# A change to a kernel

A Trainium2 kernel in Tile for eight cores. Each change is traced through the code before it is run; then its result is given, and at the end why.

## The inputs

From the reference program:

~~~python
D_MODEL = 1024
BATCH = 1
SEQ = 256
DEPTH = 2
D_MIX = D_MODEL
HG_HEADS = 4
HG_WIDTH = D_MIX // 4
HG_HEAD_DIM = HG_WIDTH // HG_HEADS
HG_KEY_DIM = 64
HG_CHUNK = 16
LRU_WIDTH = D_MIX // 4
LRU_BLOCKS = 4
LRU_BLOCK_DIM = LRU_WIDTH // LRU_BLOCKS
CONV_WIDTH = 4
LRU_C = 8.0
DA_WIDTH = D_MIX - HG_WIDTH - LRU_WIDTH
DA_HEADS = 4
DA_HEAD_DIM = DA_WIDTH // (2 * DA_HEADS)
Q_BLOCK = 128
D_FF = 3584
N_EXPERTS = 8
TOP_K = 2
N_DENSE = (DEPTH + 1) // 2
N_MOE = DEPTH // 2
DN_ALPHA = (2.0 * DEPTH) ** 0.25
DN_BETA = (8.0 * DEPTH) ** -0.25
EPS = 1e-5
PROJ_SIZES = (HG_HEADS * HG_KEY_DIM, HG_HEADS * HG_KEY_DIM, HG_WIDTH, HG_WIDTH,
              LRU_WIDTH, LRU_WIDTH, DA_WIDTH, DA_WIDTH, DA_WIDTH)
PROJ_SPLITS = tuple(sum(PROJ_SIZES[:i + 1]) for i in range(len(PROJ_SIZES) - 1))
D_PROJ = sum(PROJ_SIZES)
kernel_name = 'hybrid_hgrn2_rglru_diffattn_moe_deepnorm'
~~~

The reference program's inputs, by name, type and shape, before any split over the cores:

~~~text
x: bfloat16 [1, 256, 1024]
w_in: bfloat16 [2, 1024, 3072]
w_out: bfloat16 [2, 1024, 1024]
hg_lb_logits: bfloat16 [2, 256]
hg_norm_g: bfloat16 [2, 256]
lru_conv_w: bfloat16 [2, 4, 256]
lru_conv_b: bfloat16 [2, 256]
lru_wa: bfloat16 [2, 4, 64, 64]
lru_ba: bfloat16 [2, 256]
lru_wx: bfloat16 [2, 4, 64, 64]
lru_bx: bfloat16 [2, 256]
lru_lambda: bfloat16 [2, 256]
da_lq1: bfloat16 [2, 64]
da_lk1: bfloat16 [2, 64]
da_lq2: bfloat16 [2, 64]
da_lk2: bfloat16 [2, 64]
da_norm_g: bfloat16 [2, 512]
ln1_g: bfloat16 [2, 1024]
ln1_b: bfloat16 [2, 1024]
ln2_g: bfloat16 [2, 1024]
ln2_b: bfloat16 [2, 1024]
ffn_wg: bfloat16 [1, 1024, 3584]
ffn_wu: bfloat16 [1, 1024, 3584]
ffn_wd: bfloat16 [1, 3584, 1024]
router_w: bfloat16 [1, 1024, 8]
moe_wg: bfloat16 [1, 8, 1024, 3584]
moe_wu: bfloat16 [1, 8, 1024, 3584]
moe_wd: bfloat16 [1, 8, 3584, 1024]
~~~

## The kernel

This version passes the check below. Parts that the changes do not touch are left out, as marked.

~~~python
import math
import ml_dtypes
import numpy as np
import concourse.bass as bass
from concourse import mybir
from concourse.dve_ops import TENSOR_MUL_SAT
BF = mybir.dt.bfloat16
F32 = mybir.dt.float32
ACT = mybir.ActivationFunctionType
ALU = mybir.AluOpType
AX = mybir.AxisListType
GROUPS = [list(range(8))]
ALPHA = float((2.0 * 2) ** 0.25)
EPS = 1e-5
EMAX = 2.0 ** 60
H4 = ("core_b", "hbm")
ALL8 = ("core_a", "core_b", "hbm")
def input_shard_spec():
    return {
        "hg_lb_logits": (None, H4),
        "hg_norm_g": (None, H4),
        "lru_conv_w": (None, None, H4),
# ... lines 23 to 36 left out
def _level_tables():
    u = np.arange(128)
    mats, masks = [], []
    for L in (64, 32, 16, 8, 4, 2, 1):
        A = np.zeros((128, 128), np.float32)
        M = np.zeros((128, 128), np.float32)
# ... lines 43 to 55 left out
def _const_tables():
    bf = ml_dtypes.bfloat16
    mats, masks, pre_q, pre_k = _level_tables()
    ident = np.eye(128, dtype=np.float32)
    upper = (np.arange(128)[:, None] < np.arange(128)[None, :]).astype(np.float32)
    iota = np.broadcast_to(np.arange(256, dtype=np.float32) - 256.0, (128, 256))
    q = np.arange(128)[:, None]
    k = np.arange(128)[None, :]
    causal = np.where(k <= q, 0.0, -1e30)
    keep = np.concatenate([ident, upper, iota, np.zeros((128, 128)), causal], axis=1)
    mix = np.concatenate(mats[:4] + [pre_k] + mats[4:] + [pre_q, masks[3], ident] + masks[4:], axis=1)
    return keep.astype(bf), mix.astype(bf)
def kernel(tc, ins, outs):
    nc = tc.nc
    out = outs[0]
    V, S, G, T = nc.vector, nc.scalar, nc.gpsimd, nc.tensor
    keep_np, mix_np = _const_tables()
    keep_d = nc.inline_tensor(keep_np, name="tbl_keep")
# ... lines 74 to 79 left out
    ET = mybir.EngineType
    SYNC = mybir.DependencyInfo(mybir.DependencyClass.Sync, mybir.DependencyReason.DATA)
    from contextlib import ExitStack
    st = ExitStack()
    with st:
# ... lines 85 to 90 left out
        def ps(shape, dtype=F32, name="ps"):
            return psum_box[0].tile(shape, dtype, tag="ps", name=name)
        BLK = 14336
        OFF_FG, OFF_FU, OFF_FD, OFF_WO, OFF_WI, OFF_TBL = 0, 7168, 14336, 22528, 30720, 43008
        dmas = []
        gate = [None]
        def load(dst, src, lag=None):
            d = nc.sync.dma_start(out=dst, in_=src)
            if gate[0] is not None:
                tc.add_manual_dep(d.ins, gate[0].ins.name, SYNC, reason="exchange before bulk loads")
                gate[0] = None
            if lag and len(dmas) >= lag:
                tc.add_manual_dep(d.ins, dmas[-lag].ins.name, SYNC, reason="bounded queue")
            dmas.append(d)
            return d
        def w_in_tile(l):
            return wts.tile([128, 8, 704], BF, name=f"w_in{l}", offset=OFF_WI)
        def w_in_load(w, l, which, lag=None):
            src = ins["w_in"][l].rearrange("(k p) c -> p k c", p=128)
            plan = {
                "A": (64, 256 + 64 * hh + 1792 * role + 64 * rh, 128),
                "B": (192, 512 + 64 * hh + 1024 * role + 64 * rh, 128),
                "C": (384, 64 * hh + 2560 * role + 64 * rh, 128),
                "D": (576, 768 + 64 * hh + 256 * role, 64),
                "E": (640, 1280 + 64 * hh, 64),
            }
            for c in which:
                dst, off, n = plan[c]
                load(w[:, :, dst:dst + n], src[:, :, bass.ds(off, n)], lag)
        def w_in_dup(w, eng, dsts=(0, 512, 320)):
            for dst in dsts:
                eng.tensor_copy(w[:, :, dst:dst + 64], w[:, :, dst + 64:dst + 128])
        def w_out_load(l, lag=None):
            w = wts.tile([128, 2, 1024], BF, name=f"w_out{l}", offset=OFF_WO + 4096 * l)
            src = ins["w_out"][l]
            load(w[:, 0, :], src[bass.ds(64 * hh + 512 * role + 64 * rh, 128), :], lag)
            load(w[:, 1, :], src[bass.ds(64 * hh + 256, 128), :], lag)
            return w
        xin = moew.tile([128, 2, 1024], BF, name="xin", offset=7 * BLK)
        com = cst.tile([128, 768], BF, name="com")
        S.dma_start(out=com[:, 0:128], in_=keep_d[:, 0:128])
        load(xin[:, 0, :], ins["x"][0, 0:128, :])
        load(xin[:, 1, :], ins["x"][0, 128:256, :])
        mixt = wts.tile([128, 1792], BF, name="mixt", offset=OFF_TBL)
        w_in = [w_in_tile(0), None]
        w_in_load(w_in[0], 0, "AB")
        w_in_load(w_in[0], 0, "DC")
        load(mixt[:, 0:1152], mix_d[:, 0:1152])
        w_in_load(w_in[0], 0, "E")
        load(com[:, 128:768], keep_d[:, 128:768])
        load(mixt[:, 1152:1792], mix_d[:, 1152:1792])
        w_out = [w_out_load(0)]
        ident = com[:, 0:128]
        upper = com[:, 128:256]
        iota = com[:, 256:512]
        maskz = com[:, 512:768]
        a_low = mixt[:, 0:512]
        a_up = [mixt[:, 512:1024], mixt[:, 640:1152]]
        masks = mixt[:, 1152:1792]
        ones64 = cst.tile([64, 64], BF, name="ones64")
        ones128 = cst.tile([128, 128], BF, name="ones128")
        ones1k = cst.tile([128, 128], BF, name="ones1k")
        onesb = cst.tile([128, 128], BF, name="onesb")
        zerob = cst.tile([128, 128], BF, name="zerob")
        onesf = cst.tile([128, 128], F32, name="onesf")
        epsc = cst.tile([128, 1], F32, name="epsc")
        rows = moew.tile([128, 128], BF, name="rows", offset=6 * BLK)
        rowl = moew.tile([128, 128], BF, name="rowl", offset=6 * BLK + 512)
# ... lines 159 to 167 left out
        lnq = cst.tile([128, 1], F32, name="lnq")
        V.memset(lnq[:], math.log(0.25))
        gwt = cst.tile([128, 2, 128], BF, name="gwt")
        V.memset(gwt[:], 0.0)
        gates_w = [gwt[:, l, :] for l in range(2)]
        lbl = moew.tile([128, 2, 64], BF, name="lbl", offset=6 * BLK + 256)
        rw = cst.tile([128, 8, 8], BF, name="rw")
# ... lines 175 to 191 left out
        ag = act.tile([128, 8, 256], BF, name="ag")
        agv = ag[:].rearrange("p s (k t) -> p s k t", k=8)
        x2 = act.tile([128, 2, 8, 128], BF, name="x2")
        psum_cm = tc.psum_pool(name="psA", bufs=8)
        psum_box[0] = psum_cm.__enter__()
        def warm(n):
            pw_ = ps([128, 256], name="warm")
            for _ in range(n):
                T.matmul(pw_[:], onesb[:], filler[:], start=True, stop=True)
        filler = cst.tile([128, 256], BF, name="filler")
        V.memset(filler[:], 0.0)
        warm(7)
        for h in range(2):
            for g in range(2):
                pt = ps([128, 4, 128], BF, name="xT")
                for j in range(4):
                    kt = g * 4 + j
                    T.transpose(pt[:, j, :], xin[:, h, kt * 128:(kt + 1) * 128], ident)
                if g == 0:
                    V.tensor_copy(x2[:, h, 0:4, :], pt[:])
                else:
                    S.copy(x2[:, h, 4:8, :], pt[:])
        def split():
            V.tensor_copy(x2[:, 0].rearrange("p k (s t) -> p k s t", s=4), agv[:, 0:4].rearrange("p s k t -> p k s t"))
            d1, s1 = x2[:, 1].rearrange("p k (s t) -> p k s t", s=4), agv[:, 4:8].rearrange("p s k t -> p k s t")
            S.copy(d1[:, 0:4], s1[:, 0:4])
            V.tensor_copy(d1[:, 4:8], s1[:, 4:8])
        xo = act.tile([128, 256], F32, name="xo")
        V.tensor_copy(xo[:].rearrange("p (a k t) -> p a k t", a=1, k=8), x2[:, bass.ds(role, 1), :, bass.ds(hh * 32, 32)])
        warm(12)
        cols = cst.tile([128, 48], F32, name="cols")
        lnc = cst.tile([128, 64], F32, name="lnc")
        prm = cst.tile([128, 16], F32, name="prm")
        tl = cst.tile([128, 8], F32, name="tl")
        lb = cst.tile([128, 64], F32, name="lb")
        lp = cst.tile([128, 4], F32, name="lp")
        wdiag = [cst.tile([128, 4, 128], BF, name=f"wdiag{l}") for l in range(2)]
        def col(i, p0=0, p1=128):
            return cols[p0:p1, i:i + 1]
        def conv_diag(l):
            for j in range(4):
                V.tensor_scalar(wdiag[l][:, j, :], ident, col(32 + 4 * l + j), None, ALU.mult)
        def param_cols():
            V.tensor_copy(rows[32:44, 64:128], rows[32:44, 0:64])
            prow = ps([128, 128], BF, name="prow")
            T.transpose(prow[:], rows[:], ident)
            V.tensor_copy(cols[:], prow[:, 0:48])
        def params_rest():
            for l in range(2):
                li = 0.8 - 0.6 * math.exp(-0.3 * l)
                V.tensor_tensor(prm[:, 8 + l:9 + l], tl[:, 6 + l:7 + l], tl[:, 4 + l:5 + l], ALU.subtract)
                V.tensor_scalar(prm[:, 8 + l:9 + l], prm[:, 8 + l:9 + l], -li, None, ALU.add)
                V.tensor_scalar(prm[:, 10 + l:11 + l], cols[:, 4 + l:5 + l], 1.0 - li, None, ALU.mult)
        def late_params():
            V.tensor_tensor(tl[:, 2:3], cols[:, 43:44], cols[:, 42:43], ALU.subtract)
            V.tensor_tensor(lb[:], lbl[:, 0, :], lbl[:, 1, :], ALU.subtract)
            S.activation(tl[:, 2:3], tl[:, 2:3], ACT.Exp)
            S.activation(lb[:], lb[:], ACT.Exp)
            V.tensor_scalar(tl[:, 2:3], tl[:, 2:3], EMAX, None, ALU.min)
            conv_diag(1)
            S.activation(tl[:, 2:3], tl[:, 2:3], ACT.Ln, bias=1.0)
            V.tensor_scalar(lb[:], lb[:], 1.0, EMAX, ALU.add, ALU.min)
            V.reciprocal(lb[:], lb[:])
            prow = ps([128, 128], BF, name="prow")
            T.transpose(prow[:], rowl[:], ident)
            V.tensor_copy(lnc[:], prow[:, 0:64])
            V.tensor_scalar(prm[:, 6:7], tl[:, 2:3], -1.0, None, ALU.mult)
        LAG = 4
        fgu = wts.tile([128, 8, 2, 448], BF, name="fgu", offset=OFF_FG)
        fgh = cst.tile([128, 8, 2, 64], BF, name="fgh")
        fwd = wts.tile([128, 4, 1024], BF, name="fwd", offset=OFF_FD)
        def load_ffn():
            for i, n in enumerate(("ffn_wg", "ffn_wu")):
                src = ins[n][0].rearrange("(k p) f -> p k f", p=128)
                for k2 in range(4):
                    load(fgu[:, 2 * k2:2 * k2 + 2, i, :], src[:, 2 * k2:2 * k2 + 2, :], LAG)
                G.tensor_copy(fgh[:, :, i, :], fgu[:, :, i, 0:64])
            src = ins["ffn_wd"][0]
            G.memset(fwd[0:64, 3, :], 0.0)
            load(fwd[64:128, 3, :], src[0:64, :], LAG)
            for c in range(3):
                load(fwd[:, c, :], src[64 + 128 * c:192 + 128 * c, :], LAG)
# ... lines 274 to 276 left out
        def block_tile(kind, e):
            b = place[kind, e]
            pool, off = (moew, BLK * b) if b < 8 else (wts, BLK * (b - 8))
            if kind == "d":
                t_ = pool.tile([128, 7, 1024], BF, name=f"m{kind}{e}", offset=off)
                src = ins["moe_wd"][0, e].rearrange("(c p) d -> p c d", p=128)
            else:
                t_ = pool.tile([128, 8, 896], BF, name=f"m{kind}{e}", offset=off)
                src = ins["moe_wg" if kind == "g" else "moe_wu"][0, e].rearrange("(k p) f -> p k f", p=128)
            mw[kind, e] = t_
            return t_, src
        def moe_chunks():
            for kind, e in (("g", 0), ("u", 0), ("g", 1), ("u", 1), ("d", 0), ("g", 2), ("u", 2), ("d", 1), ("g", 3), ("u", 3),
                            ("d", 2), ("d", 3)):
                t_, src = block_tile(kind, e)
                for c in range(t_.shape[1]):
                    load(t_[:, c, :], src[:, c, :], LAG)
                    yield kind, e
        chunks = moe_chunks()
        def pump(n):
            for _ in range(n):
                next(chunks)
        def exchange(dst, src, **how):
            with tc.collective(replica_groups=GROUPS, shared_outs=[dst], sems=2) as cc:
                r, mine = cc.sems
                inc = cc.remote_dma_broadcast_einops(dst, src, remote_sem=r, local_sem=mine, **how)
                gate[0] = cc.last_trigger
                cc.wait_inc(mine, nc.gpsimd.remote_dma_broadcast_local_sem_inc, acquire_for_writing=[src], block_collective=True)
                cc.wait_inc(r, inc, acquire=[dst])
        def a2a(dst, src):
            exchange(dst[:], src[:], rearrange="R p S c -> S p R c")
        def allgather(dst8, src):
            exchange(dst8, src, repeat="R p c -> S p R c")
        def new_psum(name, bufs=8):
            nonlocal psum_cm
            psum_cm.__exit__(None, None, None)
            psum_cm = tc.psum_pool(name=name, bufs=bufs)
            psum_box[0] = psum_cm.__enter__()
        def pack(send, quarter, src, eng):
            dst = send[:].rearrange("p s (k t) -> p k s t", k=8)[:, 2 * quarter:2 * quarter + 2, :, :]
            s_ = src.rearrange("p k (s t) -> p k s t", s=8)
            if eng == 0:
                V.tensor_copy(dst, s_)
            else:
                S.copy(dst, s_)
        def mixer(l, pool, send):
            W = w_in[l]
            f_ = [pool.tile([128, 256], F32, name=f"f{i}") for i in range(7)]
            b_ = [pool.tile([128, n], BF, name=f"b{i}") for i, n in enumerate((1024, 1024, 1024, 256, 264, 256, 256, 128, 512))]
            OT = pool.tile([128, 256], BF, name="OT")
            mx = pool.tile([128, 8], F32, name="mx")
            M = act.tile([128, 8, 256], BF, tag="recv", name="scr")[:].rearrange("p a b -> p (a b)")
            if l == 0:
                def mv(k):
                    return x2[:, :, k, :]
                def ov(ap):
                    return ap.rearrange("p (a t) -> p a t", a=2)
            else:
                def mv(k):
                    return agv[:, :, k, :]
                def ov(ap):
                    return ap.rearrange("p (a t) -> p a t", a=8)
            def proj(name, c0, n):
                p_ = ps([n, 256], name=name)
                for k in range(8):
                    T.matmul(ov(p_[:]), W[:, k, c0:c0 + n], mv(k), start=(k == 0), stop=(k == 7))
                return p_
            def tokens(name, cols_of):
                p_ = ps([128, 2, 128], name=name)
                for h in range(2):
                    for k in range(8):
                        rhs = cols_of(k)
                        o_ = p_[:, h, :] if len(rhs.shape) == 2 else p_[:, h, :].rearrange("p (a c) -> p a c", a=2)
                        T.matmul(o_, x2[:, h, k, :], rhs, start=(k == 0), stop=(k == 7))
                return p_
            def project_out(parts):
                for g in range(4):
                    p_ = ps([128, 2, 256], name="pwo")
                    for j in range(2):
                        d = (2 * g + j) * 128
                        for n, (w, o) in enumerate(parts):
                            T.matmul(p_[:, j, :], w[:, d:d + 128], o, start=(n == 0), stop=(n == len(parts) - 1))
                    pack(send, g, p_[:], g % 2)
            with tc.If(pid < 4) as arm:
                ek, e1, eq, eg, gt, rs = (f_[i] for i in range(6))
                E, QE, KE = ([b_[i][:, 512 * b:512 * b + 512].rearrange("p (s t) -> p s t", s=4) for b in range(2)] for i in range(3))
# ... lines 363 to 367 left out
                else:
                    S.preload_act_table_set("natural_log_exp_and_others")
                ptm = tokens("ptm", lambda k: W[:, k, 64:320].rearrange("p (a c) -> p a c", a=2)[:, :, 0:64])
                e1v = e1[:].rearrange("p (a h c) -> p a h c", a=2, h=2)
                S.activation(e1v[:, 0], ptm[:, :, 0:64], ACT.Exp, scale=-1.0)
                V.tensor_scalar(e1v[:, 0], e1v[:, 0], EMAX, None, ALU.min)
                pf = proj("pf", 0, 128)
                if l == 0:
                    S.activation(nl, e1v[:, 0], ACT.Ln, bias=1.0)
                else:
                    V.tensor_tensor(e1v[:, 1], e1v[:, 0], lb[:].unsqueeze(1).broadcast_to([128, 2, 64]), ALU.mult)
                    S.activation(e1[:], e1[:], ACT.Ln, bias=1.0)
                    V.tensor_tensor(nl, e1v[:, 0], e1v[:, 1], ALU.subtract)
                V.tensor_copy(vi, ptm[:, :, 64:128])
                S.activation(ek[:], pf[:], ACT.Exp)
                V.tensor_scalar(ek[:], ek[:], EMAX, None, ALU.min)
                if l == 0:
                    w_in_dup(W, V, (320,))
                else:
                    pg = proj("pg", 576, 64)
                pD = []
                for b in range(2):
                    p_ = ps([128, 512], name="pD")
                    T.matmul(p_[0:64, :], nl[:, b, :], a_low, start=True, stop=True)
                    T.matmul(p_[64:128, :], nl[:, b, :], a_up[b], start=True, stop=True)
                    pD.append(p_)
                pq = proj("pq", 320, 128)
                if l == 0:
                    pg = proj("pg", 576, 64)
                    param_cols()
                cmb = ps([128, 2, 128], name="cmb")
                T.matmul(cmb[:].rearrange("p a t -> p (a t)"), zerob[:], com[:, 0:256], start=True, stop=False)
                warm(8)
                S.activation(ek[:], ek[:], ACT.Ln, bias=1.0)
                if l == 0:
                    S.activation(kk[:], ek[:], ACT.Exp, scale=-1.0)
                else:
                    S.activation(kk[:], ek[:], ACT.Exp, scale=-1.0, bias=prm[:, 6:7])
                S.activation(E[0], pD[0][:].rearrange("p (s t) -> p s t", s=4), ACT.Exp, scale=-1.0)
                S.activation(eq[:], pq[:], ACT.Exp, scale=-1.0)
                V.tensor_scalar(eq[:], eq[:], EMAX, None, ALU.min)
                V.tensor_tensor(KE[0], kk[:, 0:128].unsqueeze(1).broadcast_to([128, 4, 128]), E[0], ALU.mult)
                S.activation(E[1], pD[1][:].rearrange("p (s t) -> p s t", s=4), ACT.Exp, scale=-1.0)
                S.activation(eq[:], eq[:], ACT.Ln, bias=1.0)
                S.activation(eq[:], eq[:], ACT.Exp, scale=-1.0)
                V.tensor_tensor(KE[1], kk[:, 128:256].unsqueeze(1).broadcast_to([128, 4, 128]), E[1], ALU.mult)
                V.tensor_tensor(qq[:], pq[:], eq[:], ALU.mult)
                V.tensor_tensor(QE[0], qq[:, 0:128].unsqueeze(1).broadcast_to([128, 4, 128]), E[0], ALU.mult)
                S.activation(eg[0:64, :], pg[:], ACT.Exp, scale=-1.0)
                V.tensor_tensor(QE[1], qq[:, 128:256].unsqueeze(1).broadcast_to([128, 4, 128]), E[1], ALU.mult)
                V.tensor_scalar(eg[0:64, :], eg[0:64, :], EMAX, None, ALU.min)
                S.activation(eg[0:64, :], eg[0:64, :], ACT.Ln, bias=1.0)
                S.activation(eg[0:64, :], eg[0:64, :], ACT.Exp, scale=-1.0)
                lv, low = [], ps([128, 2, 2, 128], name="low")
                for b in range(2):
                    s_ = ps([128, 4, 128], name="slv")
                    T.matmul(low[:, b, 0, :], KE[b][0:64, 3, :], QE[b][0:64, 3, :], start=True, stop=True)
                    T.matmul(low[:, b, 1, :], kk[0:64, 128 * b:128 * b + 128], qq[0:64, 128 * b:128 * b + 128], start=True, stop=True)
                    for j, L in enumerate((64, 32, 16)):
                        for u in range(0, 128, 2 * L):
                            T.matmul(cmb[u:u + L, b, u + L:u + 2 * L], KE[b][0:64, j, u:u + L], QE[b][0:64, j, u + L:u + 2 * L],
                                     start=False, stop=False)
                    if b == 1:
                        T.matmul(cmb[:].rearrange("p a t -> p (a t)"), zerob[0:64, :], com[0:64, 0:256], start=False, stop=True)
                    for j in range(3):
                        i = j + 1 - b
                        T.matmul(s_[:, j, :], KE[b][64:128, i, :], QE[b][64:128, i, :], start=True, stop=True)
                    if b == 1:
                        T.matmul(s_[:, 3, :], KE[0][64:128, 0, :], QE[1][64:128, 3, :], start=True, stop=True)
                    lv.append(s_)
                mk = masks.rearrange("p (s t) -> p s t", s=5)
# ... lines 439 to 446 left out
                V.scalar_tensor_tensor(gt[0:64, :], pg[:], col(6 + l, 0, 64), eg[0:64, :], ALU.mult, ALU.mult)
                po = ps([64, 2, 128], name="po")
                parts = [[(vi[:, b, :], Mb[b][:, j, :]) for j in range(5)] for b in range(2)]
                parts[1] += [(vi[:, 0, :], Mp[:])]
                for b in range(2):
                    parts[b] += [(vi[:, b, :], Mc[:, b, :])]
                    for n, (v_, m_) in enumerate(parts[b]):
                        T.matmul(po[:, b, :], v_, m_, start=(n == 0), stop=(n == len(parts[b]) - 1))
                pof = po[:].rearrange("p b t -> p (b t)")
                S.activation(sq[0:64, :], pof, ACT.Square)
                pm = ps([64, 256], name="pm")
                T.matmul(pm[:], ones64[:], sq[0:64, :], start=True, stop=True)
                warm(7)
                V.tensor_tensor(gt[0:64, :], pof, gt[0:64, :], ALU.mult)
                S.activation(rs[0:64, :], pm[:], ACT.Ln, bias=epsc[0:64, :])
                S.activation(rs[0:64, :], rs[0:64, :], ACT.Exp, scale=-0.5)
                V.tensor_tensor(OT[0:64, :], rs[0:64, :], gt[0:64, :], ALU.mult)
                project_out([(w_out[l][0:64, 0, :], OT[0:64, :])])
            with arm.Else():
                sg, aa, uu, ix, hs, gl, rd = f_
                pp, wt, vt, xp, xc, sd = b_[0], b_[2], b_[3], b_[4], b_[5], b_[6]
                qk, dgl = b_[1][:, 0:512], b_[1][:, 512:1024].rearrange("p (j t) -> p j t", j=4)
                OL = b_[2][:, 512:768]
                V.memset(OL[64:128, :], 0.0)
# ... lines 471 to 479 left out
                if l == 0:
                    param_cols()
                    conv_diag(0)
                    S.activation(tl[:, 0:2], cols[:, 2:4], ACT.Exp, scale=-1.0)
                    V.tensor_scalar(tl[:, 0:2], tl[:, 0:2], EMAX, None, ALU.min)
                    S.activation(tl[:, 0:2], tl[:, 0:2], ACT.Ln, bias=1.0)
                    S.preload_act_table_set("exp_and_others")
                sc = [ps([128, 384], name=f"sc{c}") for c in range(2)]
                def softmax(c):
                    for b, (a0, a1) in enumerate(((0, 128), (128, 384))):
                        S.activation(pp[:, 384 * c + a0:384 * c + a1], sc[c][:, a0:a1], ACT.Exp, scale=0.125,
                                     bias=mx[:, 2 * c + b:2 * c + b + 1], accum_out=mx[:, 4 + 2 * c + b:5 + 2 * c + b])
                for c in range(2):
                    r0, r1 = 64 * c, 64 * c + 64
                    T.matmul(sc[c][:, 0:128], ident, maskz[:, 128:256], start=True, stop=False)
                    T.matmul(sc[c][:, 0:128], qk[r0:r1, 0:128], qk[r0:r1, 256:384], start=False, stop=True)
                    T.matmul(sc[c][:, 128:384], ident, maskz, start=True, stop=False)
                    T.matmul(sc[c][:, 128:384], qk[r0:r1, 128:256], qk[r0:r1, 256:512], start=False, stop=True)
                    V.reduce_max(mx[:, 2 * c:2 * c + 1], sc[c][:, 0:128], axis=AX.X)
                    V.reduce_max(mx[:, 2 * c + 1:2 * c + 2], sc[c][:, 128:384], axis=AX.X)
                    V.tensor_scalar(mx[:, 2 * c:2 * c + 2], mx[:, 2 * c:2 * c + 2], -0.125, None, ALU.mult)
                    softmax(c)
                    if c == 0:
                        pc = ps([128, 256], name="pc")
                        for j in range(4):
                            T.matmul(pc[:], wdiag[l][:, j, :], xp[:, j + 1:j + 257], start=(j == 0), stop=(j == 3))
                        S.activation(xc[:], pc[:], ACT.Identity, bias=col(40 + l))
                        if l == 0:
                            V.tensor_scalar(prm[:, 0:2], cols[:, 0:2], 0.5, None, ALU.mult)
                            V.tensor_scalar(prm[:, 2:4], tl[:, 0:2], -4.0, None, ALU.mult)
                plg = proj("plg", 640, 64)
                S.activation(gl[0:64, :], plg[:], ACT.Square)
                pgt = ps([128, 256], name="pgt")
                T.matmul(pgt[:], gates_w[l], xc[:], start=True, stop=True)
                S.activation(sg[:], pgt[:], ACT.Tanh, scale=0.5, bias=prm[:, l:l + 1])
                V.tensor_scalar(gl[0:64, :], gl[0:64, :], 0.044715, 1.0, ALU.mult, ALU.add)
                V.tensor_tensor(gl[0:64, :], plg[:], gl[0:64, :], ALU.mult)
                pv = tokens("pv", lambda k: W[:, k, 384:512])
                if l == 0:
                    V.tensor_tensor(lp[:, 0:2], cols[:, 8:10], cols[:, 10:12], ALU.mult)
                    V.tensor_tensor(lp[:, 2:4], cols[:, 12:14], cols[:, 14:16], ALU.mult)
                    plam = ps([128, 4], name="plam")
                    T.matmul(plam[:], onesf[:], lp[:], start=True, stop=True)
                    S.activation(tl[:, 4:8], plam[:], ACT.Exp)
                    params_rest()
                warm(6)
                S.activation(aa[0:64, :], sg[0:64, :], ACT.Exp, scale=prm[0:64, 2 + l:3 + l], bias=prm[0:64, 2 + l:3 + l])
                S.activation(gl[0:64, :], gl[0:64, :], ACT.Tanh, scale=math.sqrt(2.0 / math.pi))
                V.tensor_tensor(uu[0:64, :], aa[0:64, :], aa[0:64, :], ALU.mult)
                V.tensor_scalar(uu[0:64, :], uu[0:64, :], 1.0, -1e-18, ALU.subtract, ALU.min)
                S.preload_act_table_set("natural_log_exp_and_others")
                V.tensor_copy(vt[:], pv[:].rearrange("p h c -> p (h c)"))
                V.reciprocal(mx[:, 4:8], mx[:, 4:8])
                for b in range(2):
                    V.tensor_scalar(dgl[:, b, :], ident, mx[:, 4 + b:5 + b], None, ALU.mult)
                    V.tensor_scalar(dgl[:, 2 + b, :], ident, mx[:, 6 + b:7 + b], prm[:, 8 + l:9 + l], ALU.mult, ALU.mult)
                S.activation(uu[0:64, :], uu[0:64, :], ACT.Ln, scale=-1.0)
                S.activation(uu[0:64, :], uu[0:64, :], ACT.Exp, scale=0.5, bias=lnq[0:64, :])
                pw = ps([128, 3, 128], name="pw")
                for j, b in enumerate((0, 1, 1)):
                    for c in range(2):
                        T.matmul(pw[:, j, :], pp[:, 384 * c + 128 * j:384 * c + 128 * j + 128], dgl[:, 2 * c + b, :],
                                 start=(c == 0), stop=(c == 1))
                warm(3)
                V.scalar_tensor_tensor(ix[0:64, :], sg[64:128, :], 1.0, xc[64:128, :], ALU.add, ALU.mult)
                V.tensor_copy(wt[:, 0:384], pw[:].rearrange("p j t -> p (j t)"))
                po = ps([128, 2, 128], name="po")
                T.matmul(po[:, 0, :], vt[:, 0:128], wt[:, 0:128], start=True, stop=True)
                T.matmul(po[:, 1, :], vt[:, 0:128], wt[:, 128:256], start=True, stop=False)
                T.matmul(po[:, 1, :], vt[:, 128:256], wt[:, 256:384], start=False, stop=True)
                warm(4)
                pof = po[:].rearrange("p b t -> p (b t)")
                V.scalar_tensor_tensor(gl[0:64, :], gl[0:64, :], 1.0, plg[:], ALU.add, ALU.mult)
                V.tensor_tensor(uu[0:64, :], uu[0:64, :], ix[0:64, :], ALU.mult)
                S.activation(sd[:], pof, ACT.Square)
                pm = ps([128, 256], name="pm")
                T.matmul(pm[:], ones128[:], sd[:], start=True, stop=True)
                warm(7)
                V.tensor_tensor_scan(hs[0:64, :], aa[0:64, :], uu[0:64, :], 0.0, ALU.mult, ALU.add)
                S.activation(rd[:], pm[:], ACT.Ln, bias=epsc[:])
                S.activation(rd[:], rd[:], ACT.Exp, scale=-0.5)
                V.tensor_tensor(OL[0:64, :], hs[0:64, :], gl[0:64, :], ALU.mult)
                V.scalar_tensor_tensor(OT[:], pof, prm[:, 10 + l:11 + l], rd[:], ALU.mult, ALU.mult)
                project_out([(w_out[l][:, 0, :], OT[:]), (w_out[l][:, 1, :], OL)])
        def reduce_ln(send, n, l, xo, loads=None, last=False):
            recv = act.tile([128, 8, 256], BF, tag="recv", name="recv")
            xh = act.tile([128, 256], BF, tag="xh", name="xh")
            xl = act.tile([128, 256], BF, tag="xl", name="xl")
            V.tensor_scalar(xh[:], xo[:], ALPHA, None, ALU.mult)
            V.scalar_tensor_tensor(xl[:], xo[:], ALPHA, xh[:], ALU.mult, ALU.subtract)
            a2a(recv, send)
            if loads:
                loads()
            halves = [ps([128, 128], name=f"pr{i}") for i in range(2)]
            for i, p_ in enumerate(halves):
                T.matmul(p_[:], ident, xh[:, 128 * i:128 * i + 128], start=True, stop=False)
                T.matmul(p_[:], ident, xl[:, 128 * i:128 * i + 128], start=False, stop=False)
            warm(20)
            for i, p_ in enumerate(halves):
                for r in range(8):
                    T.matmul(p_[:], ident, recv[:, r, 128 * i:128 * i + 128], start=False, stop=(r == 7))
            pv = [p_[:].rearrange("p (k t) -> p k t", k=4) for p_ in halves]
            yb = act.tile([128, 8, 2, 32], BF, tag="yb", name="yb")
            V.tensor_copy(yb[:, 0:4, 0, :], pv[0])
            V.tensor_tensor(yb[:, 0:4, 1, :], yb[:, 0:4, 0, :], yb[:, 0:4, 0, :], ALU.mult)
            S.copy(yb[:, 4:8, 0, :], pv[1])
            S.activation(yb[:, 4:8, 1, :], pv[1], ACT.Square)
            y = act.tile([128, 256], F32, tag="y", bufs=2, name="y")
            y3 = y[:].rearrange("p (k t) -> p k t", k=8)
            pst = ps([128, 64], name="pst")
            for k in range(8):
                T.matmul(pst[:], ones1k[:], yb[:, k, :, :].rearrange("p a t -> p (a t)"), start=(k == 0), stop=(k == 7))
            if not last:
                warm(26)
            mean = act.tile([128, 32], F32, tag="mean", bufs=2, name="mean")
            m2 = act.tile([128, 32], F32, tag="m2", bufs=2, name="m2")
            V.tensor_copy(mean[:], pst[:, 0:32])
            V.tensor_tensor(m2[:], mean[:], mean[:], ALU.mult)
            V.tensor_tensor(m2[:], pst[:, 32:64], m2[:], ALU.subtract)
            V.tensor_scalar(m2[:], m2[:], 0.0, None, ALU.max)
            for i in range(2):
                V.tensor_tensor(y3[:, 4 * i:4 * i + 4, :], pv[i], mean[:].unsqueeze(1).broadcast_to([128, 4, 32]), ALU.subtract)
            S.activation(m2[:], m2[:], ACT.Ln, bias=epsc[:])
            prs = ps([128, 32], name="prs")
            S.activation(prs[:], m2[:], ACT.Exp, scale=-0.5)
            gi = 32 * (n - 1) + 8 * l
            bi = gi + 16
            gb = lnc[:, gi:gi + 8].unsqueeze(2).broadcast_to([128, 8, 32])
            bb = lnc[:, bi:bi + 8].unsqueeze(2).broadcast_to([128, 8, 32])
            V.tensor_tensor(y3, y3, gb, ALU.mult)
            V.tensor_tensor(y3, y3, prs[:].unsqueeze(1).broadcast_to([128, 8, 32]), ALU.mult)
            xn = act.tile([128, 256], BF, tag="xn", bufs=2, name="xn")
            V.tensor_tensor(xn[:].rearrange("p (k t) -> p k t", k=8), y3, bb, ALU.add)
            if not last:
                V.tensor_tensor(y3, y3, bb, ALU.add)
            return xn, y
        def ffn(pool, send):
            def tile7(out_, w):
                for k in range(8):
                    T.matmul(out_.rearrange("p (s t) -> p s t", s=8), w(k), agv[:, :, k, :], start=(k == 0), stop=(k == 7))
            h_ = [pool.tile([128, 256], BF, name=f"fh{c}") for c in range(4)]
            e = [pool.tile([128, 256], F32, name=f"fe{c}") for c in range(4)]
            V.memset(h_[3][0:64, :], 0.0)
            gu = ps([128, 256], name="gu")
            tile7(gu[:], lambda k: fgh[:, k].rearrange("p a c -> p (a c)"))
            S.activation(e[3][64:128, :], gu[0:64, :], ACT.Silu)
            V.tensor_tensor(h_[3][64:128, :], gu[64:128, :], e[3][64:128, :], ALU.mult)
            for c in range(3):
                gu = ps([128, 2, 256], name="gu")
                for i in range(2):
                    tile7(gu[:, i, :], lambda k: fgu[:, k, i, 64 + 128 * c:192 + 128 * c])
                S.activation(e[c][:], gu[:, 0, :], ACT.Silu)
                V.tensor_tensor(h_[c][:], gu[:, 1, :], e[c][:], ALU.mult)
            S.preload_act_table_set("natural_log_exp_and_others")
            for g in range(4):
                pdn = ps([128, 2, 256], name="pdn")
                for j in range(2):
                    d = (2 * g + j) * 128
                    for n, c in enumerate((3, 0, 1, 2)):
                        T.matmul(pdn[:, j, :], fwd[:, c, d:d + 128], h_[c][:], start=(n == 0), stop=(n == 3))
                pack(send, g, pdn[:], g % 2)
        def new_send():
            return act.tile([128, 8, 256], BF, tag="send", name="send")
        load_ffn()
        pump(6)
        send = new_send()
        with tc.sbuf_pool(name="mx0", bufs=1) as pool:
            mixer(0, pool, send)
        late_params()
        w_in[1] = w_in_tile(1)
        xn, xo = reduce_ln(send, 1, 0, xo, lambda: pump(6))
        S.preload_act_table_set("silu_and_others")
        allgather(ag[:], xn[:])
        w_in_load(w_in[1], 1, "ABCDE", LAG)
        w_out.append(w_out_load(1, LAG))
        pump(9)
        send = new_send()
        with tc.sbuf_pool(name="ffn", bufs=1) as pool:
            ffn(pool, send)
        xn, xo = reduce_ln(send, 2, 0, xo, lambda: pump(6))
        allgather(ag[:], xn[:])
        S.preload_act_table_set("exp_and_others")
        w_in_dup(w_in[1], V)
        split()
        pump(20)
        send = new_send()
        with tc.sbuf_pool(name="mx1", bufs=1) as pool:
            mixer(1, pool, send)
        xn, xo = reduce_ln(send, 1, 1, xo, lambda: pump(7))
        allgather(ag[:], xn[:])
        pump(85 - 54)
        split()
        new_psum("psM", 4)
        with tc.sbuf_pool(name="moe", bufs=1) as pool, tc.psum_pool(name="psAcc", bufs=1) as psacc:
            plg = ps([128, 2, 8], name="plg")
            for h in range(2):
                for k in range(8):
                    T.matmul(plg[:, h, :], x2[:, h, k, :], rw[:, k, :], start=(k == 0), stop=(k == 7))
            xt = act.tile([128, 2, 1024], BF, tag="recv", name="xt")
            m8 = pool.tile([128, 2, 8], F32, name="m8")
# ... lines 680 to 682 left out
            selb = pool.tile([128, 2, 4], BF, name="selb")
            V.tensor_tensor(selb[:], mine, m8[:, :, 1:2].broadcast_to([128, 2, 4]), ALU.is_ge)
            lo = pool.tile([128, 2, 5], F32, name="lo")
# ... lines 686 to 701 left out
            cnt = pool.tile([128, 4], mybir.dt.int32, name="cnt")
            V.tensor_scalar(cnt[:], ppos[:, 2, :], 1.0, None, ALU.max)
            pos = pool.tile([128, 2, 4], F32, name="pos")
# ... lines 705 to 708 left out
            def load_count(eng, out_, e, pats):
                r_ = eng.value_load(cnt[0:1, e:e + 1], min_val=1, max_val=256)
                regs_ = [eng.shape_register(len(pats) * e + i) for i in range(len(pats))]
                eng.move_shape(regs_, [[f(r_) for f in pat] for _, pat in pats])
                for (key, _), s_ in zip(pats, regs_):
                    out_[key, e] = s_
            def one(r_):
                return (1, r_)
            def full(n):
                return lambda r_: (1, (r_ - 1) // 128 * (n - 1) + 1)
            def count(e):
                load_count(T, rT, e, (("n", [one]), ("n2", [full(256)]), ("nt", [full(128)])))
                load_count(S, rS, e, (("pair", [lambda r_: (256, 2), one]), ("pad", [lambda r_: (264, 2), one]), ("one", [one])))
                load_count(V, rV, e, (("pair", [lambda r_: (256, 2), one]), ("pad", [lambda r_: (264, 2), one]), ("one", [one]),
                                      ("nt", [lambda r_: (128, 4), full(128)])))
            def shp(ap, r):
                return ap.shape_from_register(r)
            Ps = {}
            def onehot(e):
                Ps[e] = pool.tile([128, 2, 256], BF, tag="P", bufs=2, name="P")
                for h in range(2):
                    V.tensor_scalar(Ps[e][:, h, :], iota, pos[:, h, e:e + 1], None, ALU.is_equal)
            onehot(0)
            acc = [psacc.tile([128, 2, 256], F32, name=f"acc{g}") for g in range(4)]
# ... lines 733 to 735 left out
            cw = pool.tile([128, 2, 1], F32, name="cw")
# ... lines 737 to 739 left out
            cwb = pool.tile([128, 2, 4, 2], BF, name="cwb")
            V.tensor_copy(cwb[:, :, :, 0], lo[:, :, 0:4])
            V.tensor_tensor(cwb[:, :, :, 1], lo[:, :, 0:4], cwb[:, :, :, 0], ALU.subtract)
            cws = pool.tile([128, 4, 2], F32, name="cws")
            PT = pool.tile([128, 4, 2, 256], BF, name="PT")
            yT = x2[:].rearrange("p a k t -> p (a k t)").rearrange("p (d s) -> p d s", d=8)
            ysl = ag[:].rearrange("p a b -> p (a b)").rearrange("p (s d) -> p s d", s=2)
            xgs = [act.tile([128, 8, 256], BF, tag="send", name="xgA"), wts.tile([128, 8, 256], BF, name="xgB", offset=OFF_TBL)]
            hm = [pool.tile([128, 7, 256], BF, name=f"hm{i}") for i in range(2)]
            def gather(e):
                P = Ps[e]
# ... lines 751 to 776 left out
            def up_gate(e):
                wg_, wu_, xg, h_ = mw["g", e], mw["u", e], xgs[e % 2], hm[e % 2]
                for c in range(4):
# ... lines 780 to 788 left out
                    sl = pool.tile([128, 2, 264], F32, tag="sl", bufs=2, name="sl")
# ... lines 790 to 825 left out
            def scatter(e):
                for g in range(4):
                    for j in range(2):
                        d = 128 * (2 * g + j)
                        T.matmul(acc[g][:, j, :], ysl[:, 0, d:d + 128], PT[:, e, 0, :], start=False, stop=False)
                        T.matmul(shp(acc[g][:, j, :], rT["n2", e]), ysl[:, 1, d:d + 128], shp(PT[:, e, 1, :], rT["n2", e]),
                                 start=False, stop=(e == 3 and j == 1))
# ... lines 833 to 858 left out
        fin = moew.tile([32, 1024], BF, name="fin", offset=BLK)
# ... lines 860 to 867 left out
        res = moew.tile([32, 8, 1024], BF, name="res", offset=2 * BLK)
# ... lines 869 to 872 left out
~~~

## The check

Each version is built for the chip and then run in the instruction-level simulator with its race detector on. The run must end, and the outputs must be finite and agree with the reference within bounds. A version can fail by a data race, a semaphore race, a deadlock, NaN or inf, wrong values, a read of memory that it has not written, or a refusal by the build. The simulator fills memory that was never written with NaN and refuses most reads of bytes that still belong to an earlier tile. Tile gives a tile its slot at its first write; tiles of one tag take their slots in the order in which the code first writes them, while other ready work may be reordered; a deadlock over slots is found when the kernel is built.

## Change 1, to the kernel above

~~~diff
--- before.py
+++ after.py
@@ -135,9 +135,9 @@
         w_in = [w_in_tile(0), None]
         w_in_load(w_in[0], 0, "AB")
         w_in_load(w_in[0], 0, "DC")
+        load(com[:, 128:768], keep_d[:, 128:768])
         load(mixt[:, 0:1152], mix_d[:, 0:1152])
         w_in_load(w_in[0], 0, "E")
-        load(com[:, 128:768], keep_d[:, 128:768])
         load(mixt[:, 1152:1792], mix_d[:, 1152:1792])
         w_out = [w_out_load(0)]
         ident = com[:, 0:128]
@@ -234,7 +234,9 @@
         def param_cols():
             V.tensor_copy(rows[32:44, 64:128], rows[32:44, 0:64])
             prow = ps([128, 128], BF, name="prow")
+            warm(5)
             T.transpose(prow[:], rows[:], ident)
+            warm(8)
             V.tensor_copy(cols[:], prow[:, 0:48])
         def params_rest():
             for l in range(2):
@@ -397,7 +399,7 @@
                     param_cols()
                 cmb = ps([128, 2, 128], name="cmb")
                 T.matmul(cmb[:].rearrange("p a t -> p (a t)"), zerob[:], com[:, 0:256], start=True, stop=False)
-                warm(8)
+                warm(18)
                 S.activation(ek[:], ek[:], ACT.Ln, bias=1.0)
                 if l == 0:
                     S.activation(kk[:], ek[:], ACT.Exp, scale=-1.0)
@@ -452,11 +454,12 @@
                     parts[b] += [(vi[:, b, :], Mc[:, b, :])]
                     for n, (v_, m_) in enumerate(parts[b]):
                         T.matmul(po[:, b, :], v_, m_, start=(n == 0), stop=(n == len(parts[b]) - 1))
+                    warm(3)
                 pof = po[:].rearrange("p b t -> p (b t)")
                 S.activation(sq[0:64, :], pof, ACT.Square)
                 pm = ps([64, 256], name="pm")
                 T.matmul(pm[:], ones64[:], sq[0:64, :], start=True, stop=True)
-                warm(7)
+                warm(9)
                 V.tensor_tensor(gt[0:64, :], pof, gt[0:64, :], ALU.mult)
                 S.activation(rs[0:64, :], pm[:], ACT.Ln, bias=epsc[0:64, :])
                 S.activation(rs[0:64, :], rs[0:64, :], ACT.Exp, scale=-0.5)
@@ -489,6 +492,14 @@
                     for b, (a0, a1) in enumerate(((0, 128), (128, 384))):
                         S.activation(pp[:, 384 * c + a0:384 * c + a1], sc[c][:, a0:a1], ACT.Exp, scale=0.125,
                                      bias=mx[:, 2 * c + b:2 * c + b + 1], accum_out=mx[:, 4 + 2 * c + b:5 + 2 * c + b])
+                def normalizer(c):
+                    V.reciprocal(mx[:, 4 + 2 * c:6 + 2 * c], mx[:, 4 + 2 * c:6 + 2 * c])
+                    for b in range(2):
+                        rc = mx[:, 4 + 2 * c + b:5 + 2 * c + b]
+                        if c == 0:
+                            V.tensor_scalar(dgl[:, b, :], ident, rc, None, ALU.mult)
+                        else:
+                            V.tensor_scalar(dgl[:, 2 + b, :], ident, rc, prm[:, 8 + l:9 + l], ALU.mult, ALU.mult)
                 for c in range(2):
                     r0, r1 = 64 * c, 64 * c + 64
                     T.matmul(sc[c][:, 0:128], ident, maskz[:, 128:256], start=True, stop=False)
@@ -498,6 +509,8 @@
                     V.reduce_max(mx[:, 2 * c:2 * c + 1], sc[c][:, 0:128], axis=AX.X)
                     V.reduce_max(mx[:, 2 * c + 1:2 * c + 2], sc[c][:, 128:384], axis=AX.X)
                     V.tensor_scalar(mx[:, 2 * c:2 * c + 2], mx[:, 2 * c:2 * c + 2], -0.125, None, ALU.mult)
+                    if c == 1:
+                        normalizer(0)
                     softmax(c)
                     if c == 0:
                         pc = ps([128, 256], name="pc")
@@ -507,54 +520,52 @@
                         if l == 0:
                             V.tensor_scalar(prm[:, 0:2], cols[:, 0:2], 0.5, None, ALU.mult)
                             V.tensor_scalar(prm[:, 2:4], tl[:, 0:2], -4.0, None, ALU.mult)
+                if l == 0:
+                    V.tensor_tensor(lp[:, 0:2], cols[:, 8:10], cols[:, 10:12], ALU.mult)
+                    V.tensor_tensor(lp[:, 2:4], cols[:, 12:14], cols[:, 14:16], ALU.mult)
                 plg = proj("plg", 640, 64)
                 S.activation(gl[0:64, :], plg[:], ACT.Square)
                 pgt = ps([128, 256], name="pgt")
                 T.matmul(pgt[:], gates_w[l], xc[:], start=True, stop=True)
                 S.activation(sg[:], pgt[:], ACT.Tanh, scale=0.5, bias=prm[:, l:l + 1])
-                V.tensor_scalar(gl[0:64, :], gl[0:64, :], 0.044715, 1.0, ALU.mult, ALU.add)
-                V.tensor_tensor(gl[0:64, :], plg[:], gl[0:64, :], ALU.mult)
-                pv = tokens("pv", lambda k: W[:, k, 384:512])
                 if l == 0:
-                    V.tensor_tensor(lp[:, 0:2], cols[:, 8:10], cols[:, 10:12], ALU.mult)
-                    V.tensor_tensor(lp[:, 2:4], cols[:, 12:14], cols[:, 14:16], ALU.mult)
                     plam = ps([128, 4], name="plam")
                     T.matmul(plam[:], onesf[:], lp[:], start=True, stop=True)
                     S.activation(tl[:, 4:8], plam[:], ACT.Exp)
                     params_rest()
-                warm(6)
+                pv = tokens("pv", lambda k: W[:, k, 384:512])
+                normalizer(1)
+                V.tensor_scalar(gl[0:64, :], gl[0:64, :], 0.044715, 1.0, ALU.mult, ALU.add)
+                V.tensor_tensor(gl[0:64, :], plg[:], gl[0:64, :], ALU.mult)
+                V.tensor_copy(vt[:], pv[:].rearrange("p h c -> p (h c)"))
+                warm(4)
+                pw = ps([128, 3, 128], name="pw")
+                for j, b in enumerate((0, 1, 1)):
+                    for c in range(2):
+                        T.matmul(pw[:, j, :], pp[:, 384 * c + 128 * j:384 * c + 128 * j + 128], dgl[:, 2 * c + b, :],
+                                 start=(c == 0), stop=(c == 1))
+                warm(4)
+                V.tensor_copy(wt[:, 0:384], pw[:].rearrange("p j t -> p (j t)"))
+                po = ps([128, 2, 128], name="po")
+                T.matmul(po[:, 0, :], vt[:, 0:128], wt[:, 0:128], start=True, stop=True)
+                T.matmul(po[:, 1, :], vt[:, 0:128], wt[:, 128:256], start=True, stop=False)
+                T.matmul(po[:, 1, :], vt[:, 128:256], wt[:, 256:384], start=False, stop=True)
+                warm(5)
+                pof = po[:].rearrange("p b t -> p (b t)")
                 S.activation(aa[0:64, :], sg[0:64, :], ACT.Exp, scale=prm[0:64, 2 + l:3 + l], bias=prm[0:64, 2 + l:3 + l])
                 S.activation(gl[0:64, :], gl[0:64, :], ACT.Tanh, scale=math.sqrt(2.0 / math.pi))
                 V.tensor_tensor(uu[0:64, :], aa[0:64, :], aa[0:64, :], ALU.mult)
                 V.tensor_scalar(uu[0:64, :], uu[0:64, :], 1.0, -1e-18, ALU.subtract, ALU.min)
                 S.preload_act_table_set("natural_log_exp_and_others")
-                V.tensor_copy(vt[:], pv[:].rearrange("p h c -> p (h c)"))
-                V.reciprocal(mx[:, 4:8], mx[:, 4:8])
-                for b in range(2):
-                    V.tensor_scalar(dgl[:, b, :], ident, mx[:, 4 + b:5 + b], None, ALU.mult)
-                    V.tensor_scalar(dgl[:, 2 + b, :], ident, mx[:, 6 + b:7 + b], prm[:, 8 + l:9 + l], ALU.mult, ALU.mult)
+                V.scalar_tensor_tensor(ix[0:64, :], sg[64:128, :], 1.0, xc[64:128, :], ALU.add, ALU.mult)
+                V.scalar_tensor_tensor(gl[0:64, :], gl[0:64, :], 1.0, plg[:], ALU.add, ALU.mult)
+                S.activation(sd[:], pof, ACT.Square)
                 S.activation(uu[0:64, :], uu[0:64, :], ACT.Ln, scale=-1.0)
                 S.activation(uu[0:64, :], uu[0:64, :], ACT.Exp, scale=0.5, bias=lnq[0:64, :])
-                pw = ps([128, 3, 128], name="pw")
-                for j, b in enumerate((0, 1, 1)):
-                    for c in range(2):
-                        T.matmul(pw[:, j, :], pp[:, 384 * c + 128 * j:384 * c + 128 * j + 128], dgl[:, 2 * c + b, :],
-                                 start=(c == 0), stop=(c == 1))
-                warm(3)
-                V.scalar_tensor_tensor(ix[0:64, :], sg[64:128, :], 1.0, xc[64:128, :], ALU.add, ALU.mult)
-                V.tensor_copy(wt[:, 0:384], pw[:].rearrange("p j t -> p (j t)"))
-                po = ps([128, 2, 128], name="po")
-                T.matmul(po[:, 0, :], vt[:, 0:128], wt[:, 0:128], start=True, stop=True)
-                T.matmul(po[:, 1, :], vt[:, 0:128], wt[:, 128:256], start=True, stop=False)
-                T.matmul(po[:, 1, :], vt[:, 128:256], wt[:, 256:384], start=False, stop=True)
-                warm(4)
-                pof = po[:].rearrange("p b t -> p (b t)")
-                V.scalar_tensor_tensor(gl[0:64, :], gl[0:64, :], 1.0, plg[:], ALU.add, ALU.mult)
                 V.tensor_tensor(uu[0:64, :], uu[0:64, :], ix[0:64, :], ALU.mult)
-                S.activation(sd[:], pof, ACT.Square)
                 pm = ps([128, 256], name="pm")
                 T.matmul(pm[:], ones128[:], sd[:], start=True, stop=True)
-                warm(7)
+                warm(12)
                 V.tensor_tensor_scan(hs[0:64, :], aa[0:64, :], uu[0:64, :], 0.0, ALU.mult, ALU.add)
                 S.activation(rd[:], pm[:], ACT.Ln, bias=epsc[:])
                 S.activation(rd[:], rd[:], ACT.Exp, scale=-0.5)
@@ -568,13 +579,14 @@
             V.tensor_scalar(xh[:], xo[:], ALPHA, None, ALU.mult)
             V.scalar_tensor_tensor(xl[:], xo[:], ALPHA, xh[:], ALU.mult, ALU.subtract)
             a2a(recv, send)
+            warm(20)
             if loads:
                 loads()
             halves = [ps([128, 128], name=f"pr{i}") for i in range(2)]
             for i, p_ in enumerate(halves):
                 T.matmul(p_[:], ident, xh[:, 128 * i:128 * i + 128], start=True, stop=False)
                 T.matmul(p_[:], ident, xl[:, 128 * i:128 * i + 128], start=False, stop=False)
-            warm(20)
+            warm(3)
             for i, p_ in enumerate(halves):
                 for r in range(8):
                     T.matmul(p_[:], ident, recv[:, r, 128 * i:128 * i + 128], start=False, stop=(r == 7))
@@ -590,15 +602,17 @@
             for k in range(8):
                 T.matmul(pst[:], ones1k[:], yb[:, k, :, :].rearrange("p a t -> p (a t)"), start=(k == 0), stop=(k == 7))
             if not last:
-                warm(26)
+                warm(38)
+            m2 = act.tile([128, 32], F32, tag="m2", bufs=2, name="m2")
             mean = act.tile([128, 32], F32, tag="mean", bufs=2, name="mean")
-            m2 = act.tile([128, 32], F32, tag="m2", bufs=2, name="m2")
+            def centred(i):
+                V.tensor_tensor(y3[:, 4 * i:4 * i + 4, :], pv[i], mean[:].unsqueeze(1).broadcast_to([128, 4, 32]), ALU.subtract)
             V.tensor_copy(mean[:], pst[:, 0:32])
             V.tensor_tensor(m2[:], mean[:], mean[:], ALU.mult)
+            centred(0)
             V.tensor_tensor(m2[:], pst[:, 32:64], m2[:], ALU.subtract)
+            centred(1)
             V.tensor_scalar(m2[:], m2[:], 0.0, None, ALU.max)
-            for i in range(2):
-                V.tensor_tensor(y3[:, 4 * i:4 * i + 4, :], pv[i], mean[:].unsqueeze(1).broadcast_to([128, 4, 32]), ALU.subtract)
             S.activation(m2[:], m2[:], ACT.Ln, bias=epsc[:])
             prs = ps([128, 32], name="prs")
             S.activation(prs[:], m2[:], ACT.Exp, scale=-0.5)
@@ -645,9 +659,11 @@
         send = new_send()
         with tc.sbuf_pool(name="mx0", bufs=1) as pool:
             mixer(0, pool, send)
-        late_params()
         w_in[1] = w_in_tile(1)
-        xn, xo = reduce_ln(send, 1, 0, xo, lambda: pump(6))
+        def first_window():
+            pump(6)
+            late_params()
+        xn, xo = reduce_ln(send, 1, 0, xo, first_window)
         S.preload_act_table_set("silu_and_others")
         allgather(ag[:], xn[:])
         w_in_load(w_in[1], 1, "ABCDE", LAG)
~~~

### Trace

1. Hunks in order.
 - The load of `com[:, 128:768]` moves before the `mixt` load.
 - `param_cols` gains `warm(5)` and `warm(8)` around its transpose (PSUM tag `ps`, 8 bufs).
 - In the If arm, `warm(8)` becomes 18 after `cmb`, `warm(3)` enters the `po` loop, and 7 becomes 9.
 - In the Else arm, `normalizer(c)` splits the reciprocal of `mx[:, 4:8]` and the four `dgl` writes. `lp`, `plam`, `pv`, `pw` and `po` move, and so do the `vt`, `wt`, `ix`, `gl`, `sd` operations.
 - `reduce_ln` gains `warm(20)` before `loads()`, later warms change count, and centring interleaves with `m2`.
 - `late_params` moves into the first `reduce_ln`, after `pump(6)`.

2. Does the moved load change what a reader sees? `com[:, 128:768]` holds `upper`, `iota` and `maskz`; the columns and source are the same. No lag is passed, so no `dmas[-lag]` edge arises for it. The later lag edges index the tail of `dmas`, which still holds completed-order-independent entries. Readers such as `com[:, 0:256]` for `cmb` come later in the code, so Tile's dependency reaches them.

3. `param_cols`: can the added warms starve the slots? In the If arm, l = 0, code order of first writes is ptm, pf, pD0, pD1, pq, pg, warm, prow, warm, cmb, warm, low, slv0, slv1, po, pm. Tiles still wanted when `prow` is written: pD0, pD1, pq, pg, that is 4, plus prow makes 5. ptm and pf have readers (`vi`, `ek`) coded before and independent of these warms.

4. Would strict rotation over 8 slots matter? Numbered from 0, slv1 is the 14th tile (index 13) and would land on index 5, pg, whose last reader is `V.scalar_tensor_tensor(gt[0:64, :], pg[:], ...)` after the mask lines. Those lines are left out but consume `lv`, so rotation would be a cycle there. Slots, however, are taken from a free pool at first write. At slv1 the live set is pg, cmb, low, slv0, slv1 (pD0, pD1 and pq are read by `E[b]` and `qq` operations that need nothing later on the PE). That is 5 of 8, so the cycle does not form. Each warm tile has no reader and frees after its last matmul.

5. If arm, `warm(3)` inside the `po` loop: b = 0 closes its group with `stop` on the last part, then the warm writes its own tile, then b = 1 starts. A warm tile is a separate slot padded to a bank, so its `start=True` clears bits in its own bank only. The same holds for `warm(18)` while `cmb` has an open group: the Trainium skill limits the clear to the 2 KiB bank and quadrants written.

6. Else arm, normaliser. c = 0: `softmax(0)` writes `mx[:, 4:6]` by `accum_out`. At c = 1, `normalizer(0)` takes the reciprocal of `mx[:, 4:6]` and writes `dgl[:, 0:2, :]`. `softmax(1)` then writes `mx[:, 6:8]`, disjoint, and reads bias `mx[:, 2:4]`. `normalizer(1)` inverts `mx[:, 6:8]` and writes `dgl[:, 2:4, :]`. Every column is inverted once. Does `dgl` overlap `qk`, still read by the c = 1 scores? `qk` is `b_[1][:, 0:512]` and `dgl` `b_[1][:, 512:1024]`, so they are disjoint.

7. Is `prm[:, 8 + l]` written before `normalizer(1)`? For l = 0 `params_rest()` stands above `pv = tokens(...)`, and `normalizer(1)` below it. It loops both l, so column 9 is ready for layer 1. Its own inputs are `tl[:, 4:8]` from `plam`, from `lp`, whose two products read `cols` written by `param_cols()` at the top of the arm. Both pointer scalars, `rc` and `prm`, are F32.

8. `gl`: Square of `plg`, then `V.tensor_scalar`, then times `plg`, then Tanh, then `scalar_tensor_tensor` with `plg`, then `OL` use. The new order keeps that chain. `uu`: square, subtract, Ln, Exp, times `ix`, scan; `ix` is now written before the product. `wt` takes `b_[2][:, 0:384]`, clear of `OL` at 512:768. `vt` is copied before `po` reads it, and `wt` after `pw`. `sd` reads `pof` after the three `po` matmuls.

9. Could PE and Vector wait on each other in the new order? PE reaches `pw` after both normalisers, which need `pp` sums, `prm` and `ident`, all from earlier PE work. Vector's `wt` copy needs `pw`; `po` needs `wt`; the ACT Square needs `po`; `pm` needs `sd`. No Vector item ahead of these needs `pm`. `plg` lives longest; around `pw` and `po` the live tiles are plg, pw, po and a warm, below 8.

10. `reduce_ln`: the m2 and mean handles swap, but they have separate tags. `centred(0)` and `centred(1)` follow `mean`'s copy; `pv[i]` is their one PSUM input. `m2` is squared, then subtracted from `pst`, then clamped, in order. `warm(20)` before `loads()` touches neither `recv` nor `send`; `gate[0]` is still consumed by the first load in `pump(6)`.

11. `late_params` after `pump(6)`: does anything use its results sooner? `lnc` is read at `gb`, below `loads()` in the same `reduce_ln`. `lb`, `prm[:, 6:7]` and `wdiag[1]` are for layer 1. Good on order. Its `prow` precedes the halves, with a copy reader, so few slots are live.

12. The sharper question: it reads `rowl` and `lbl`, in `moew` at 6*BLK+512 and 6*BLK+256. Could the six pumped chunks land there first? Gate and up blocks have 8 chunks, so chunks 1–12 are g0 and the first 4 of u0. A hit needs block 6 assigned to g0 or u0; `place` is left out. The six chunks of g0 are pumped before the mixer already, and `param_cols` there reads `rows` in block 6, so g0 is likely not there. For u0 the deciding line is unseen. The sizes leave eight `moew` blocks, and by the last window 47 chunks fill g0, u0, g1, u1, d0, g2, so holding block 6 until u2 would be consistent, but no printed line proves it.

13. Weighing: slots, wiring and values all close. The riskiest new access is the read of `rowl` after `pump(6)`; no printed line shows u0 in block 6, and `lnc`'s ordering is closed by `loads()` standing above `gb`. The forecast is a pass, with the unseen `place` as the remaining doubt.

Verdict before the run: it passes the check (chance of passing: 84 in 100).

### Result

The version passed the check.

## Why change 1 passed

A near version was refused by the build:

~~~text
AssertionError: scalar_tensor_tensor: in0 and in1 cannot both be in PSUM; an instruction reads at most one non-scalar input from PSUM (copy one to SBUF first)
~~~

From that version to this one:

~~~diff
--- before.py
+++ after.py
@@ -605,8 +605,9 @@
                 warm(38)
             m2 = act.tile([128, 32], F32, tag="m2", bufs=2, name="m2")
-            mean = pst[:, 0:32]
+            mean = act.tile([128, 32], F32, tag="mean", bufs=2, name="mean")
             def centred(i):
-                V.tensor_tensor(y3[:, 4 * i:4 * i + 4, :], pv[i], mean.unsqueeze(1).broadcast_to([128, 4, 32]), ALU.subtract)
-            V.scalar_tensor_tensor(m2[:], mean, 1.0, mean, ALU.mult, ALU.mult)
+                V.tensor_tensor(y3[:, 4 * i:4 * i + 4, :], pv[i], mean[:].unsqueeze(1).broadcast_to([128, 4, 32]), ALU.subtract)
+            V.tensor_copy(mean[:], pst[:, 0:32])
+            V.tensor_tensor(m2[:], mean[:], mean[:], ALU.mult)
             centred(0)
             V.tensor_tensor(m2[:], pst[:, 32:64], m2[:], ALU.subtract)
~~~

The layer-norm statistics in `reduce_ln` are where the near version broke. `pst` is a PSUM tile and each `pv[i]` is a view of one, and the rewritten lines combine both with the mean. The deciding rule, stated by the message for `scalar_tensor_tensor`, is that the instruction reads at most one non-scalar input from PSUM. The Trainium skill agrees and adds that trn2 would read the second as zeros without an error; the builder refuses such a kernel instead.

This version keeps `V.tensor_copy(mean[:], pst[:, 0:32])`, so `mean` lies in SBUF. The square then has no PSUM input. `V.tensor_tensor(m2[:], pst[:, 32:64], m2[:], ALU.subtract)` has one, and each `centred(i)` has one, `pv[i]`.

The near version set `mean = pst[:, 0:32]`. Its `V.scalar_tensor_tensor(m2[:], mean, 1.0, mean, ALU.mult, ALU.mult)` then took PSUM as in0 and in1, which is the instruction the message names. In the same version `centred` would have paired `pv[i]` with a PSUM `mean`, a second breach that the build had not reached (not run). The kernel before the change was protected by the same `mean` tile and copy.

The trace in hindsight. The forecast was right. Step 10 decided the statistics: "`pv[i]` is their one PSUM input" holds because `mean` is copied first. It checked the order of the `m2` lines but not the square's operands, where the near version failed, and step 13 placed the main risk elsewhere.

Step 3 is false in "slv1, po, pm": `warm(3)` stands inside the loop over `b`, so the first writes run slv1, po, warm, warm, pm. The live count at `prow` is unaffected. Step 9's "all from earlier PE work" is false of `ident`, which a DMA loads into `com[:, 0:128]`; its conclusion stands, since that load waits for no PE work. Step 10's "`m2` is squared" is inexact: `mean` is squared into `m2`.

Step 4's rotation cycle rested on left-out mask lines, and step 12 on the left-out `place`. The pass settles that doubt for the simulator: `rowl` and `lbl` were still valid after `pump(6)`.

To carry over. When a Vector operation is rewritten or its operand becomes a view of a PSUM tile, count the non-scalar PSUM inputs of every instruction that reads that name; apart from the `MATCH_VALUE_LOAD` pairs that the PSUM page exempts, two are refused by the build, even if both are the same view.
